# A change to a kernel

A Trainium2 kernel in raw Bass. Each change is traced through the code before it is run; then its result is given, and at the end why.

## The inputs

From the reference program:

~~~python
D_MODEL = 1024
BATCH = 1
SEQ = 512
DEPTH = 2
DEC_BATCH = 8
DEC_SEQ = 8
PAST_LEN = 256
PAGE_SIZE = 128
D_ATTN = D_MODEL // 2
ATTN_HEAD_DIM = 64
N_ATTN_HEADS = D_ATTN // ATTN_HEAD_DIM
ATTN_SCALE = ATTN_HEAD_DIM ** -0.5
D_REC = D_MODEL - D_ATTN
REC_EXPAND = 128
N_REC_HEADS = D_REC // REC_EXPAND
REC_DV = D_REC // N_REC_HEADS
REC_CHUNK = 64
D_FF = 4 * D_MODEL
DILATED_PATTERNS = ((128, 1), (512, 4), (2048, 16))
MAX_WINDOW = max(w for w, _ in DILATED_PATTERNS)
BAND_BLOCK = 128
NUM_BUCKETS = 32
MAX_DISTANCE = MAX_WINDOW
RMS_EPS = 1e-6
NEG_INF = -1e30
MIN_FORGET = 1e-30
IN_COLS = 4 * D_REC + 3 * D_ATTN
kernel_name = "hymba_hgrn2_dilated_swa_decoder_step"
_drawn_inputs = setup_inputs
def setup_inputs(seed: int = 0) -> dict:
    key = jax.random.key(seed)
    ks = jax.random.split(key, 18)
    f32 = jnp.float32
    nrm = lambda k, shape, scale: scale * jax.random.normal(k, shape, f32)
    win = min(MAX_WINDOW, PAST_LEN)
    return {
        "x_prompt": nrm(ks[0], (BATCH, SEQ, D_MODEL), 1.0),
        "x_sample": nrm(ks[1], (DEC_BATCH, DEC_SEQ, D_MODEL), 1.0),
        "state_hgrn": nrm(ks[2], (DEPTH, DEC_BATCH, N_REC_HEADS, REC_EXPAND, REC_DV), 0.5),
        "cache_k": nrm(ks[3], (DEPTH, DEC_BATCH, win, N_ATTN_HEADS, ATTN_HEAD_DIM), 1.0),
        "cache_v": nrm(ks[4], (DEPTH, DEC_BATCH, win, N_ATTN_HEADS, ATTN_HEAD_DIM), 1.0),
        "rel_bias": nrm(ks[5], (NUM_BUCKETS, N_ATTN_HEADS), 0.5),
        "lb_raw": nrm(ks[6], (DEPTH, D_REC), 0.5),
        "w_in": nrm(ks[7], (DEPTH, D_MODEL, IN_COLS), D_MODEL ** -0.5),
        "w_out": nrm(ks[8], (DEPTH, D_MODEL, D_MODEL), D_MODEL ** -0.5),
        "w_up": nrm(ks[9], (DEPTH, D_MODEL, D_FF), D_MODEL ** -0.5),
        "w_down": nrm(ks[10], (DEPTH, D_FF, D_MODEL), D_FF ** -0.5),
        "g_mix_pre": 1.0 + nrm(ks[11], (DEPTH, D_MODEL), 0.02),
        "g_mix_post": 1.0 + nrm(ks[12], (DEPTH, D_MODEL), 0.02),
        "g_mlp_pre": 1.0 + nrm(ks[13], (DEPTH, D_MODEL), 0.02),
        "g_mlp_post": 1.0 + nrm(ks[14], (DEPTH, D_MODEL), 0.02),
        "g_rec_out": 1.0 + nrm(ks[15], (DEPTH, D_REC), 0.02),
        "g_attn_out": 1.0 + nrm(ks[16], (DEPTH, D_ATTN), 0.02),
    }
def setup_inputs(seed=0):
    import zlib
    import numpy as np
    out = dict(_drawn_inputs(seed))
    spreads = {}
    factors = {'g_mix_post': 3.021,
     'g_mlp_pre': 3.179,
     'g_mlp_post': 9.603,
     'g_rec_out': 18.788,
     'g_attn_out': 10.838}
    for name, (base, spread) in spreads.items():
        noise = np.random.default_rng([zlib.crc32(name.encode()), seed]).standard_normal(out[name].shape)
        drawn = base * np.exp(spread * noise) if base else spread * noise
        out[name] = __import__('jax').numpy.asarray(drawn.astype(out[name].dtype))
    for name, factor in factors.items():
        out[name] = (out[name] * factor).astype(out[name].dtype)
    return out
~~~

## The kernel

This version passes the check below. Parts that the changes do not touch are left out, as marked.

~~~python
from collections import namedtuple
from contextlib import ExitStack
import numpy as np
import concourse.bass as bass
from concourse import mybir
F32 = mybir.dt.float32
F32R = mybir.dt.float32r
U8 = mybir.dt.uint8
ALU = mybir.AluOpType
ACT = mybir.ActivationFunctionType
AX = mybir.AxisListType
P = 128
DEPTH, D, FF = 2, 1024, 4096
TP, NB, TB = 512, 8, 8
TS = NB * TB
TT = TP + TS
KC = D // P
HR, HA, DH = 4, 8, 64
HP = HA // 2
PAST = 256
# ... lines 21 to 26 stand in the diff
N_PAR = 4 * KC + HR + HP
NQ = 4
LEVELS, S_LEVELS = 8, 4
BLOCKS = 100
RING = 4
WIDE = (320, 256)
FIRST = (0, 320)
PRO = (64, 0)
TILES = (((64, P), (192, P), (0, TS)), ((0, P), (P, P)))
Out = namedtuple("Out", "n l ph i kind h k tile loads last ev evn")
# ... lines 37 to 41 left out
def phases():
    i_units = []
    for h in range(2):
        units = []
        for kind in ORDER[h]:
            o = KINDS.index(kind)
            if kind in ("I", "V"):
                for pair in range(2):
                    units.append(((4 * o + 2 * pair, 4 * o + 2 * pair + 1),
                                  [(kind, h, pair, t) for t in range(len(TILES[h]))]))
# ... lines 52 to 60 left out
    seq = [("IA", i_units[0]), ("IB", i_units[1][:cut]), ("OA", o_units(0)), ("IB", i_units[1][cut:])]
# ... lines 62 to 70 left out
def schedule():
    outs, loads, lo_on, count = [], [], [], {"a": 0, "d": 0}
    for l in range(DEPTH):
        at = {}
        for ph, units in phases():
            for blocks, made in units:
                mine = tuple(range(len(loads), len(loads) + len(blocks)))
                loads += [l * BLOCKS + b for b in blocks]
                for j, (kind, h, k, tile) in enumerate(made):
# ... lines 80 to 85 left out
def steps_at():
    at = {}
    def put(ph, i, *step):
        at.setdefault((ph, i), []).append(step)
    put("IA", 1, "norm_sum", 3, 1)
    for p in range(6):
        put("IA", 1 + p, "post", 3, 1, p)
    put("IA", 8, "norm_sum", 0, 1)
    for p in range(5):
        put("IA", 9 + p, "pre", 0, 1, p)
    for lv in range(LEVELS):
        for g in range(2):
            put("IA", 9 + 2 * lv + g, "lev", 0, lv, g)
    put("IA", 18, "bias_in", 0, 0)
    put("IA", 18, "bias_in", 0, 1)
    put("IA", 25, "state_in", 0)
# ... lines 102 to 108 stand in the diff
    put("IA", 28, "v_store", 0)
    span = [("IA", i) for i in range(32)] + [("IB", i) for i in range(IB_CUT)]
    for u in range(8):
        put(*span[26 + u], "pv", 0, u)
        put(*span[25 + u], "pt", 0, u)
        put(*span[24 + u], "sc", 0, u)
    put("IA", 26, "bias_in", 0, 2)
    put("IA", 28, "bias_in", 0, 3)
    put("IB", 0, "upd", 0)
    put("IB", 0, "state_in", 1)
    put("IB", 0, "vc_in", 0)
    put("IB", 1, "v_t")
# ... lines 121 to 131 stand in the diff
        put("IB", 4 + 2 * p, "s_pv", p)
        put("IB", 3 + 2 * p, "s_pt", p)
        put("IB", 2 + 2 * p, "s_div", p)
        put("IB", 1 + 2 * p, "s_sc", p)
        if p + 1 < HP:
            put("IB", 1 + 2 * p, "kc_in", p + 1)
            put("IB", 1 + 2 * p, "kc_own", p + 1)
# ... lines 139 to 144 stand in the diff
    put("IB", 16, "a_spr", 0, 1)
    for lv in range(LEVELS):
        for g in range(2):
            i = 10 + max(0, 2 * lv + g - 1)
            put(*(("IB", i) if i < IB_CUT else ("OA", i - IB_CUT)), "lev", 1, lv, g)
    put("OA", 7, "k_t", 1)
    put("IB", 18, "upd", 1)
    put("IB", 18, "norm_sum", 1, 0)
# ... lines 153 to 162 left out
    put("IB", 25, "r_sum", 1)
    put("IB", 27, "r_spr", 1, 0)
    put("U0A", 0, "r_spr", 1, 1)
    put("U0A", 0, "state_out")
    span = [("U0A", i) for i in range(8)] + [("D0A", i) for i in range(8)]
    for u in range(8):
        put(*span[3 + u], "pv", 1, u)
        put(*span[2 + u], "pt", 1, u)
        put(*span[1 + u], "sc", 1, u)
    put("U0A", 3, "bias_in", 1, 2)
    put("U0A", 5, "bias_in", 1, 3)
    put("D0A", 3, "a_sq", 1)
    put("D0A", 4, "a_sum", 1)
    put("D0A", 6, "a_spr", 1, 0)
    put("D0A", 7, "a_spr", 1, 1)
# ... lines 178 to 190 left out
def steps_of(at, o):
# ... lines 192 to 207 left out
    if o.l == 0 and o.ph == "IA":
# ... lines 209 to 225 left out
def rel_buckets(dist):
    exact = NBUCKET // 2
    d = np.maximum(dist, exact).astype(np.float32)
    large = exact + (np.log(d / exact) / np.float32(np.log(MAXDIST / exact)) * (NBUCKET - exact)).astype(np.int32)
    return np.where(dist < exact, dist, np.minimum(large, NBUCKET - 1))
def constants():
    eye = np.eye(P, dtype=np.float32)
    row = np.arange(P)
    sums = (row[:, None] // DH == np.arange(32)[None] % 2)
    spread = (row[:, None] % 32 == np.arange(P)[None] // DH)
    seq_of_tok = (row % TS // TB)[:, None] == np.arange(NB)[None]
    pair, seq, head, tok = row // 32, row // 16 % 2, row // TB % 2, row % TB
    head_of_row = head[:, None] == np.arange(2)[None]
# ... lines 239 to 245 stand in the diff
        h = 1 << (lv - 1)
        t = r // h * 2 * h + h + r % h
        masks.append((s // (2 * h) == t // (2 * h)) & (s // h % 2 == 0))
    masks = np.stack(masks, 1).astype(np.uint8)
    dist = 511 - np.arange(NREL)
    count = sum(((dist >= 0) & (dist % d == 0) & (dist <= w)).astype(int) for w, d in WINDOWS)
    rel = np.zeros((NBUCKET + 1, NREL), np.float32)
    rel[rel_buckets(np.maximum(dist, 0)), np.arange(NREL)] = 8.0 * (count > 0)
    rel[NBUCKET] = np.where(count > 0, 8.0 * np.log(np.maximum(count, 1)), NEG)
    return cst, masks, rel
# ... lines 256 to 263 left out
def build(nc, xT, w, par, lbr, relb, s0, kcT, vc, cst_d, msk_d, rel_d, yT, sp_o, kT_o, v_o, ss_o, rel_row, rel_scr):
    ctx = ExitStack()
    at = [1152]
    def place(name, shape, dt=F32, offset=None):
        size = int(np.prod(shape[1:])) * (1 if dt == U8 else 4)
        if offset is None:
            offset = at[0]
            at[0] += (size + 31) // 32 * 32
        return nc.alloc_sbuf_tensor_at(name, list(shape), dt, offset=offset)
# ... lines 273 to 277 left out
    hh, hl, reg, key, vt, va = [], [], [], [], [], []
    for h in range(2):
        n = WIDE[h]
        for tiles, starts, name, shape, dt in ((hh, o_hh, "h_high", [P, KC, n], F32R), (hl, o_hl, "h_rest", [P, KC, n], F32R),
                                               (reg, o_reg, "reg", [P, 24, n], F32), (key, o_key, "key", [P, HP, n], F32),
                                               (vt, o_vt, "v_tok", [P, 3 - h, 512], F32),
# ... lines 284 to 286 left out
            if tiles is vt and h:
                at[0] += 4 * HP * TB
    o_f = at[0]
    at[0] += 4096
    f2 = [place(f"f_tot2_{h}", [P, HR, WIDE[h] // 2], offset=o_f) for h in range(2)]
    f4 = [place(f"f_tot4_{h}", [P, HR, WIDE[h] // 4], offset=o_f + 8 * WIDE[h]) for h in range(2)]
    f_small = [[place(f"f_tot{8 << i}_{h}", [P, HR, (WIDE[h] if i == 0 else 256) // (8 << i)]) for i in range(5)]
               for h in range(2)]
    states = place("states", [P, HR, 3, P])
    kts = place("ks_tok", [P, HR // 2 * P])
# ... lines 297 to 307 stand in the diff
    ts_new = place("ts_new", [P, HP * (TS + 2 * TB)])
    prm = place("prm", [P, DEPTH, N_PAR])
    lb = place("lb", [P, DEPTH, HR])
    lbc = place("lbc", [P, 2, HR])
    lbi = place("lb_inv", [P, DEPTH, HR])
    eps = place("eps", [P, 1])
    mx = place("mx", [P, 16])
    den = place("den", [P, 2 * HA])
    den2 = place("den2", [P, 2 * HA])
    rn = place("head_norm", [P, WIDE[0]])
    assert at[0] <= 229344, at[0]
    ident = cst[:, 0:P]
    head_spread = cst[:, P:2 * P]
    seq_mask = cst[:, 256:264]
# ... lines 322 to 327 stand in the diff
    qq = [reg[h][:, 4:8, :] for h in range(2)]
    qa = [reg[h][:, 8:12, :] for h in range(2)]
    gg = [reg[h][:, 12:16, :] for h in range(2)]
    kb = [reg[h][:, 16:20, :] for h in range(2)]
    sc = [place(f"sc{h}", [P, HR, 256], offset=part(h, 20)) for h in range(2)]
    scs = place("scs", [P, HR // 2, TS], offset=part(0, 20) + 4096)
    acc = [reg[h][:, 0:8, :] for h in range(2)]
    uh = [place(f"u_high{h}", [P, KC, WIDE[h]], F32R, offset=part(h, 8)) for h in range(2)]
    ul = [place(f"u_rest{h}", [P, KC, WIDE[h]], F32R, offset=part(h, 16)) for h in range(2)]
    o_raw, o_sq, ao = fz, qq, qa
    kt = [place("k_tok0", [P, HR, 2, P], offset=part(1, 20)), place("k_tok1", [P, HR, 2, P], offset=part(0, 16))]
    a_sq = [place(f"att_sq{h}", [P, HP, WIDE[h]], offset=o_vt[h]) for h in range(2)]
    s_in = [place(f"s_in{a}", [P, NB, P], offset=o)
            for a, o in enumerate((o_f, o_hh[0], part(1, 12), part(1, 20)))]
    v_exp = place("v_exp", [P, NB, P], offset=o_hl[0])
    kc = [place(f"kc{s}", [P, HP, PAST + TB], offset=o) for s, o in enumerate((part(0, 16), o_vt[1]))]
    vcs = [[place(f"vc{i}{s}", [P, 2, 512], offset=o) for s, o in enumerate(two)]
           for i, two in enumerate(((o_hh[0] + 16 * WIDE[0], o_hl[0] + 16 * WIDE[0]), (o_va[1], part(1, 8))))]
    mo = [place(f"mo{i}", [P, 2, P], offset=o_key[1] + 2048 * i) for i in range(2)]
    prob = [place("prob0", [P, 2, 256], offset=o_key[1]), place("prob1", [P, 2, 512], offset=o_hh[1] + 4096)]
    pt = [place("prob_t0", [P, 2, 256], offset=o_key[1] + 2048), place("prob_t1", [P, 2, 512], offset=o_hl[1] + 4096)]
    bias = [[place(f"bias0_{s}", [P, 2, 256], offset=o_va[1] + 2048 * s) for s in range(2)],
            [place(f"bias1_{s}", [P, 2, 512], offset=o) for s, o in enumerate((o_vt[0], o_f))]]
    rel_sb = place("rel_sb", [P, NREL], offset=o_key[1])
    rel_r = place("rel_r", [P, NREL], offset=o_vt[1])
    rel_l = place("rel_l", [P, HA], offset=o_vt[1] + 4 * NREL)
    ps = ctx.enter_context(nc.psum_tensor("ps", [P, 8, 512], F32))
# ... lines 355 to 361 stand in the diff
             "ss_done", "ss_max", "sp_exp", "sp_norm", "sp_t", "spt_there", "spv_done", "mo_set", "sel_done", "so_there",
             "a_sq", "a_den", "a_ms", "a_root", "a_inv", "a_spr", "a_scaled", "a_hi", "a_lo",
             "sq", "ssq", "n_ms", "n_root", "n_inv", "nap", "x_even", "x_odd", "h_hi", "h_even", "h_odd",
             "u_sq", "u_set", "dv", "st_out", "k_out", "v_out", "y_out"]
    S = {n: ctx.enter_context(nc.semaphore(n)) for n in names}
    outs, loads = schedule()
    at_slot = steps_at()
# ... lines 369 to 371 left out
    for o in outs:
        free_at[o.n] = o.last
        for v in o.last:
# ... lines 375 to 387 left out
    def pro(h, c=None):
        return slice(PRO[h], PRO[h] + 256) if c is None else slice(PRO[h] + c * P, PRO[h] + c * P + P)
    def tot(h, lv):
        return (fz[h], f2[h][:], f4[h][:])[lv] if lv < 3 else f_small[h][lv - 3][:]
    def level_of(h, lv, g):
# ... lines 393 to 395 left out
        cols = slice(0, WIDE[h]) if all_ else pro(h)
        src = tot(h, lv - 1)
        skip = TS // 8 if lv == 4 and h == 0 else 0
        f = src[:, 2 * g:2 * g + 2, skip:skip + 2 * n].rearrange("p a (n two) -> p a n two", two=2)
        return s, n, cols, f
    heads = [slice(2 * g, 2 * g + 2) for g in range(2)]
    with nc.Block() as block:
        @block.sync
        def _(sp):
# ... lines 405 to 410 left out
            for v in range(RING):
                load(v)
                if v == 0:
                    sp.dma_start(cst[:], cst_d).then_inc(S["c_in"], 16)
# ... lines 415 to 430 left out
            def rel_tab(l, n):
                b, h = n // HA, n % HA
                rows = slice(32 * (h // 2) + 16 * b + TB * (h % 2), 32 * (h // 2) + 16 * b + TB * (h % 2) + TB)
                if n == 0:
                    sp.wait_ge(S["tab_in"], 16)
                sp.dma_start(ts_cache[rows, :], bass.AP(rel_scr, h * NREL + 255, [[HA * NREL - 1, TB], [1, PAST]]))\
# ... lines 437 to 440 left out
            def state_in(l, a):
                sp.wait_ge(S["blk"], by[l, "IA", 25 if a in (0, 2) else 31].n + 1)
# ... lines 443 to 449 left out
                sp.dma_start(s_in[a][:].rearrange("p b v -> p (b v)"),
                             s0[l * HR + a:l * HR + a + 1].rearrange("o p b v -> p (o b v)")).then_inc(S[f"s0_in{a}"], 16)
            def s_upd(l, q):
                if q % 2 == 0:
                    return
                sp.wait_ge(S["s_new"], 8 * l + 2 * q + 2)
                for a in (q // 2, q // 2 + 2):
                    sp.dma_start(ss_o[l * HR + a:l * HR + a + 1].rearrange("o p b v -> p (o b v)"),
                                 s_in[a][:].rearrange("p b v -> p (b v)")).then_inc(S[f"s_out{q // 2}"], 16)
# ... lines 459 to 477 left out
            def kc_in(l, p):
                if p:
                    sp.wait_ge(S["ss_done"], HP * l + p)
                else:
                    sp.wait_ge(S["k_t"], 4 * l + 2)
# ... lines 483 to 485 left out
            def vc_in(l, p):
                if p > 1:
                    sp.wait_ge(S["spv_done"], HP * l + p - 1)
                else:
                    sp.wait_ge(S["blk"], by[l, "IA", 31].n + 1)
# ... lines 491 to 500 left out
            def v_store(l, h):
# ... lines 502 to 505 left out
                if h == 0:
                    sp.dma_start(v_o[l:l + 1, TP:TT, :].rearrange("o p n -> p (o n)"), va[0][0:TS, 2, :]).then_inc(S["v_out"], 16)
# ... lines 508 to 530 left out
        def _(pool):
# ... lines 532 to 542 left out
            def lev(l, h, lv, g):
# ... lines 544 to 547 left out
                if lv == 1:
                    if h and g == 0:
                        pool.wait_ge(S["s_out0"], 32 * l + 32)
# ... lines 551 to 557 left out
            def wide(l, i):
                if i == 0:
                    pool.wait_ge(S["v_there"], l + 1)
                    pool.wait_ge(*evicted(l, "I", 0, 1, 2))
                else:
                    pool.wait_ge(S["su_done"], 4 * l + 2)
                V.tensor_tensor(v_exp[:], vt[0][:, 2, i * P:i * P + P].unsqueeze(1).broadcast_to([P, NB, P]),
                                seq_mask.unsqueeze(2).broadcast_to([P, NB, P]), ALU.mult).then_inc(S["v_wide"], 1)
            def s_upd(l, q):
                if q == 1:
                    wide(l, 1)
            def kc_own(l, p):
                if p:
                    pool.wait_ge(S["ss_done"], HP * l + p)
                else:
                    pool.wait_ge(S["k_t"], 4 * l + 2)
                    pool.wait_ge(*evicted(l, "K", 0, HP - 1))
                for s in range(2):
                    c = TB * (2 * p + s)
                    V.tensor_copy(kc[s][:, :, PAST:PAST + TB], key[0][:, :, c:c + TB]).then_inc(S["k_own"], 1)
            def r_spr(l, h, g):
# ... lines 579 to 582 left out
            def a_spr(l, h, g):
# ... lines 584 to 594 left out
        def _(act):
            A = nc.scalar
            def high(v):
                act.wait_ge(S[f"w_in{v % RING}"], 16 * (v // RING + 1))
                A.activation(whi[:, v % RING], raw[:, v % RING], ACT.Copy).then_inc(S["w_hi"], 1)
            def square(m, c, src, n):
# ... lines 601 to 604 left out
                A.activation(sqs[:, c % 2, 0:n], src, ACT.Square).then_inc(S["sq"], 1)
# ... lines 606 to 612 left out
            def norm_sum(l, k, h):
# ... lines 614 to 617 left out
                A.activation(every[:, 0:WIDE[h]], ps[:, 7, 0:WIDE[h]], ACT.Sqrt, bias=eps[:], scale=1.0 / D)\
# ... lines 619 to 628 left out
            def pre(l, k, h, p):
# ... lines 630 to 632 left out
                for c in (2 * p, 2 * p + 1):
                    act.wait_ge(S["nap"], 8 * m + c + 1)
                    A.activation(hh[h][:, c, :], acc[h][:, c, :], ACT.Copy).then_inc(S["h_hi"], 1)
# ... lines 636 to 638 left out
            def evict(o):
# ... lines 640 to 642 left out
                if o.kind == "F":
                    A.activation(kb[o.h][:, o.k, :], src, ACT.Sigmoid, scale=-1.0)
                    A.activation(fz[o.h][:, o.k, :], src, ACT.Sigmoid).then_inc(S["ev_a"], 1)
                elif o.kind in ("Q", "G", "U"):
# ... lines 647 to 649 left out
                    if o.kind == "U":
                        A.activation(tmp[:, s, 0:n], src, ACT.Relu).then_inc(S["ev_a"], 1)
                        ups[0] += 1
                        uses[s] = (S["u_sq"], ups[0])
                    else:
                        A.activation(tmp[:, s, 0:n], src, ACT.Sigmoid).then_inc(S["gate"], 1)
                        gates[0] += 1
                        uses[s] = (S["ev_d"], o.evn)
                elif o.kind in ("I", "V"):
# ... lines 659 to 661 left out
                    dst = (vt if o.kind == "I" else va)[o.h]
                    A.activation(dst[0:rows, o.tile, 256 * o.k:256 * o.k + 256], ps[0:rows, o.n % GEMM_BANKS, 0:256],
                                 ACT.Copy).then_inc(S["ev_a"], 1)
                elif o.kind == "QA":
                    A.activation(qa[o.h][:, o.k, :], src, ACT.Copy).then_inc(S["ev_a"], 1)
                elif o.kind == "K":
                    if o.l and o.k == 0:
                        act.wait_ge(S["k_out"], 32 * o.l)
                    A.activation(key[o.h][:, o.k, :], src, ACT.Copy).then_inc(S["ev_a"], 1)
                elif o.kind == "O":
                    square(norm_no(o.l, 1, o.h), o.k, src, n)
                    A.activation(acc[o.h][:, o.k, :], src, ACT.Copy).then_inc(S["ev_a"], 1)
            def after(o):
                n = WIDE[o.h]
                if o.kind == "U":
# ... lines 677 to 681 left out
                    A.activation(tmp[:, 2 + k % 2, 0:n], tmp[:, s, 0:n], ACT.Square)
                    A.activation(uh[o.h][:, o.k, :], tmp[:, s, 0:n], ACT.Square).then_inc(S["u_sq"], 1)
                elif o.kind == "D" and o.tile == NQ - 1:
                    act.wait_ge(S["ev_d"], o.evn)
                    square(norm_no(o.l, 3, o.h), o.k, acc[o.h][:, o.k, :], n)
            def k_t(l, h):
                for g in range(2):
                    act.wait_ge(S["k_t"], 4 * l + 2 * h + g + 1)
                    A.activation(kt[h][:, heads[g]], ps[:, 3 + g, :].rearrange("p (a c n) -> p a c n", a=2, c=2), ACT.Copy)\
                        .then_inc(S["k_there"], 1)
                    if g == 1 and h == 0:
# ... lines 693 to 708 stand in the diff
            def r_sum(l, h):
                n = WIDE[h]
                act.wait_ge(S["r_ms"], 2 * l + h + 1)
                if l or h:
                    act.wait_ge(S["a_spr"], 8 * l + 4 * h)
                A.activation(rn[:, 0:n], ps[:, 2, 0:n], ACT.Sqrt, bias=eps[:], scale=1.0 / P).then_inc(S["r_root"], 1)
            def r_spr(l, h, g):
                k = 4 * l + 2 * h + g
                act.wait_ge(S["r_scaled"], k + 1)
                if g == 0:
                    if h == 0:
                        act.wait_ge(S["s_out1"], 32 * l + 32)
                    else:
                        act.wait_ge(S["blk"], by[l, "IB", 27].n + 1)
                A.activation(hh[h][:, heads[g], :], o_sq[h][:, heads[g], :], ACT.Copy).then_inc(S["r_hi"], 1)
            def sc_(l, h, u):
# ... lines 725 to 728 left out
                for s in range(2):
                    ins = A.activation(prob[h][:, s, 0:k], prob[h][:, s, 0:k], ACT.Exp, bias=mx[:, 4 + o + s:5 + o + s],
                                       scale=0.125, accum_out=den[:, c + s:c + s + 1])
                ins.then_inc(S["p_exp"], 1)
            def pt_(l, h, u):
# ... lines 734 to 739 left out
                A.activation(pt[h][:, :, 0:k], src, ACT.Copy).then_inc(S["pt_there"], 1)
            def pv(l, h, u):
# ... lines 742 to 744 left out
                A.activation(ao[h][:, u // 2, pro(h, u % 2)], src, ACT.Copy).then_inc(S["ao_there"], 1)
            def s_sc(l, p):
                act.wait_ge(S["ss_max"], 4 * (HP * l + p) + 4)
                A.activation(ps_s[:], ps_s[:], ACT.Exp, bias=mx[:, 1:2], scale=0.125,
                             accum_out=mx[:, 2:3]).then_inc(S["sp_exp"], 1)
            def s_pt(l, p):
                act.wait_ge(S["sp_t"], HP * l + p + 1)
                A.activation(pts[:, 0:2 * P], ps[:, 6, 0:256], ACT.Copy)
                A.activation(pts[0:TS, 2 * P:3 * P], ps[0:TS, 6, 256:384], ACT.Copy).then_inc(S["spt_there"], 1)
            def s_sel(l, p):
                act.wait_ge(S["sel_done"], HP * l + p + 1)
                A.activation(ao[0][:, :, 16 * p:16 * p + 16], ps[:, 7, 0:64].rearrange("p (j t) -> p j t", j=HP), ACT.Copy)\
                    .then_inc(S["so_there"], 1)
            def a_sq_(l, h):
# ... lines 759 to 761 left out
                A.activation(a_sq[h][:], ao[h], ACT.Square).then_inc(S["a_sq"], 1)
            def a_sum(l, h):
                act.wait_ge(S["a_ms"], 2 * l + h + 1)
                act.wait_ge(S["r_spr"], 8 * l + 4 * h + 4)
                if h == 0:
                    A.activation(rn[:, 0:TS], ps[:, 2, 0:TS], ACT.Sqrt, bias=eps[:], scale=1.0 / DH)
                A.activation(rn[:, pro(h)], ps[:, 2, pro(h)], ACT.Sqrt, scale=1.0 / DH).then_inc(S["a_root"], 1)
            def a_spr(l, h, g):
                k = 4 * l + 2 * h + g
                act.wait_ge(S["a_scaled"], 2 * k + 2)
                A.activation(hh[h][:, HR + 2 * g:HR + 2 * g + 2, :], a_sq[h][:, heads[g], :], ACT.Copy).then_inc(S["a_hi"], 1)
# ... lines 773 to 775 left out
            high(0)
            norm_sum(0, 0, 0)
            high(1)
            for p in range(4):
                pre(0, 0, 0, p)
            high(2)
            high(3)
# ... lines 783 to 790 stand in the diff
                if o.kind == "U":
                    after(o)
                for v in free_at[o.n]:
                    if v + RING < n_loads:
                        act.wait_ge(S["blk"], o.n + 1)
                        high(v + RING)
                if o.kind == "D":
# ... lines 798 to 800 left out
        def _(pe):
            held = {}
            def take(*keys):
                for k in keys:
                    if k in held:
                        pe.wait_ge(*held[k])
            def gemm(o):
# ... lines 808 to 811 left out
                take(bank)
                hi, lo = (uh[h], ul[h]) if o.kind == "D" else (hh[h], hl[h])
                slot = o.loads[0] % RING
                for c in range(KC):
                    if (o.ph, o.i) in ready:
                        ready[o.ph, o.i](o, c)
                    for i, (wt, xt) in enumerate(((wlo, hi), (whi, lo), (whi, hi))):
                        flags = dict(start=(c == 0 and i == 0), stop=(c == KC - 1 and i == 2))
                        if o.kind in ("I", "V"):
                            t0, rows = TILES[h][o.tile]
                            last = pe.matmul(ps[0:rows, bank, 0:256].rearrange("p (s n) -> p s n", s=2),
                                             xt[:, c, t0:t0 + rows], wt[:, slot:slot + 2, c, :], **flags)
                        else:
                            last = pe.matmul(ps[:, bank, 0:n], wt[:, slot, c, :], xt[:, c, :], **flags)
                last.then_inc(S["blk"], 1)
                held[bank] = (S["ev_" + o.ev], o.evn)
# ... lines 828 to 831 left out
            def mixed(o, c):
                pe.wait_ge(S["r_lo" if c < HR else "a_lo"], 4 * o.l + 2 * o.h + c % 4 // 2 + 1)
# ... lines 834 to 839 left out
            ready = {("IA", 0): normed, ("IB", 0): normed, ("OA", 0): mixed, ("OB", 0): mixed, ("U0A", 0): normed,
                     ("U0B", 0): normed, ("D0A", 0): upped, ("D0B", 0): upped, ("D1A", 0): upped, ("D1B", 0): upped,
                     ("D2", 0): upped, ("D2", 1): upped, ("D3A", 0): upped, ("D3B", 0): upped}
            def norm_sum(l, k, h):
                m = norm_no(l, k, h)
                pe.wait_ge(S["ssq"], 7 * m + 7)
                take(7)
                pe.matmul(ps[:, 7, 0:WIDE[h]], ones[:], ssq[:, 0:WIDE[h]], start=True, stop=True).then_inc(S["n_ms"], 1)
                held[7] = (S["n_root"], m + 1)
            def rel(l):
                pe.wait_ge(S["c_in"], 64)
                pe.wait_ge(S["one_set"], 3)
                for n, cols in enumerate((slice(0, 512), slice(512, NREL))):
                    pe.matmul(ps[0:HA, 5 + n, 0:cols.stop - cols.start], rel_l[0:NBUCKET + 1, :],
                              rel_r[0:NBUCKET + 1, cols], start=True, stop=True).then_inc(S["rel_mm"], 1)
                    held[5 + n] = (S["rel_cp"], n + 1)
            def lev(l, h, lv, g):
# ... lines 857 to 866 left out
                take(bank)
# ... lines 868 to 873 left out
                for i in range(2):
                    a = 2 * g + i
                    for c in range(2):
                        o0 = (2 * i + c) * n
                        last = pe.matmul(to(ps[:, bank, o0:o0 + n]), kb[h][:, a, pro(h, c)], right(qq[h][:, a, pro(h, c)]),
                                         start=True, stop=True)
                if h == 0 and lv < S_LEVELS:
                    n = n // 2
                    take(5 + g)
                    held[5 + g] = (S["q_up"], 16 * k + 2 * lv + g + 1)
                    for i in range(2):
                        a, o0 = 2 * g + i, i * n
                        last = pe.matmul(to(ps[TS * g:TS * g + TS, 5 + g, o0:o0 + n]), kb[0][:, a, 0:TS], right(qq[0][:, a, 0:TS]),
                                         start=True, stop=True)
                last.then_inc(S["lv"], 1)
                held[bank] = (S["q_up"], 16 * k + 2 * lv + g + 1)
            def k_t(l, h):
                k = 2 * l + h
                for g in range(2):
                    pe.wait_ge(S["k_up"], 14 * k + 12 + g + 1)
                    take(3 + g)
                    for i in range(2):
                        for c in range(2):
                            o0 = (2 * i + c) * P
                            last = pe.transpose(ps[:, 3 + g, o0:o0 + P], kb[h][:, 2 * g + i, pro(h, c)], ident)
                    n = 5 * l + 3 * h + g + 1
                    held[3 + g] = (S["k_there"], n)
                    if g == 1 and h == 0:
                        take(2)
                        for a in range(HR):
                            r, o0 = TS * (a // 2), a % 2 * P
                            last = pe.matmul(ps[r:r + TS, 2, o0:o0 + P], kb[0][:, a, 0:TS], ident, start=True, stop=True)
                        held[2] = (S["k_there"], 5 * l + 3)
                    last.then_inc(S["k_t"], 1)
            def upd(l, h):
                for g in range(2):
                    pe.wait_ge(S["k_there"], 5 * l + 3 * h + g + 1)
                    take(3 + g)
                    for i in range(2):
                        a = 2 * g + i
                        for c in range(2):
                            o0 = (2 * i + c) * P
                            last = pe.matmul(ps[:, 3 + g, o0:o0 + P], kt[h][:, a, c, :], vt[h][:, c, a * P:a * P + P],
                                             start=True, stop=True)
                    last.then_inc(S["u_done"], 1)
                    held[3 + g] = (S["st_done"], 8 * l + 4 * h + 2 * g + 2)
            def out(l, h):
                k = 2 * l + h
                for g in range(2):
                    pe.wait_ge(S["q_up"], 16 * k + 14 + g + 1)
                    pe.wait_ge(S["st_done"], 8 * l + 4 * h + 2 * g + 2)
                    take(3 + g)
                    for i in range(2):
                        a = 2 * g + i
                        for c in range(2):
                            o0 = (2 * i + c) * P
                            prev = 2 * h + c - 1
                            last = pe.matmul(ps[:, 3 + g, o0:o0 + P], vt[h][:, c, a * P:a * P + P],
                                             sc[h][:, a, c * P:c * P + P], start=True, stop=(prev < 0))
                            if prev >= 0:
                                last = pe.matmul(ps[:, 3 + g, o0:o0 + P], states[:, a, prev % 3, :],
                                                 qq[h][:, a, pro(h, c)], start=False, stop=True)
                    last.then_inc(S["o_done"], 1)
# ... lines 937 to 965 stand in the diff
                for m in range(2):
                    r = slice(TS * m, TS * m + TS)
                    last = pe.matmul(ps[:, 3 + m, :].rearrange("p (b v) -> p b v", b=4), kts[r, i * P:i * P + P],
# ... lines 969 to 976 stand in the diff
                for a in range(HR):
                    last = pe.matmul(ps[32 * a:32 * a + 32, 2, 0:WIDE[h]], ones[:, 0:32], o_sq[h][:, a, :], start=True, stop=True)
                last.then_inc(S["r_ms"], 1)
                held[2] = (S["r_root"], 2 * l + h + 1)
            def r_spr(l, h, g):
                pe.wait_ge(S["r_inv"], 2 * l + h + 1)
                take(3, 4)
                for i in range(2):
                    a = 2 * g + i
                    pe.matmul(ps[:, 3 + i, 0:WIDE[h]], ones[32 * a:32 * a + 1, :], rn[32 * a:32 * a + 1, 0:WIDE[h]],
                              start=True, stop=True).then_inc(S["r_spr"], 1)
                    held[3 + i] = (S["r_mul"], 8 * l + 4 * h + a + 1)
            def sc_(l, h, u):
# ... lines 990 to 993 left out
                take(5, 6)
                spans = [(0, min(i + 1, 2), key[0], 64)] + ([(2, i - 1, key[1], 0)] if i >= 2 else [])
                for b0, nb, src, c0 in spans:
                    for s in range(2):
                        r = slice(DH * s, DH * s + DH)
                        last = pe.matmul(ps[:, 5 + s, b0 * P:(b0 + nb) * P], qa[h][r, j, pro(h, u % 2)],
                                         src[r, j, c0:c0 + nb * P], start=True, stop=True)
                last.then_inc(S["s_done"], 1)
                held[5], held[6] = (S["s_max"], 3 * n + 1), (S["s_max"], 3 * n + 2)
            def pt_(l, h, u):
                n, i = unit(l, h, u), 2 * h + u % 2
                pe.wait_ge(S["p_exp"], n + 1)
                take(7) if h == 0 else take(3, 4)
                for s in range(2):
                    for j in range(i + 1):
                        dst = ps[:, 7, (s * (i + 1) + j) * P:(s * (i + 1) + j + 1) * P] if h == 0 else \
                            ps[:, 3 + s, j * P:j * P + P]
                        last = pe.transpose(dst, prob[h][:, s, j * P:j * P + P], ident)
                last.then_inc(S["p_t"], 1)
                for b in ((7,) if h == 0 else (3, 4)):
                    held[b] = (S["pt_there"], n + 1)
            def pv(l, h, u):
# ... lines 1016 to 1019 left out
                take(2 if h == 0 else 7)
                bank, c0 = (2 if h == 0 else 7), 0
                for j in range(i + 1):
                    for s in range(2):
                        a = 2 * jj + s
                        last = pe.matmul(ps[DH * s:DH * s + DH, bank, c0:c0 + P], va[j // 2][:, j % 2, a * DH:a * DH + DH],
                                         pt[h][:, s, j * P:j * P + P], start=(j == 0), stop=(j == i))
                last.then_inc(S["pv_done"], 1)
                held[bank] = (S["ao_there"], n + 1)
            def s_sc(l, p):
                n = HP * l + p
                pe.wait_ge(S["qb"], n + 1)
                take(5)
# ... lines 1033 to 1035 left out
                pe.wait_ge(S["k_own"], 2 * n + 2)
                for s in range(2):
                    for j in range(HP):
                        last = pe.matmul(ps[32 * j:32 * j + 32, 5, 0:PAST + TB], q[:, s, j, :], kc[s][:, j, :],
                                         start=(s == 0), stop=(s == 1))
                last.then_inc(S["ss_done"], 1)
                held[5] = (S["ss_max"], 4 * n + 2)
            def s_pt(l, p):
                n = HP * l + p
                pe.wait_ge(S["sp_norm"], n + 1)
                take(6)
                for k2 in range(2):
                    pe.transpose(ps[:, 6, k2 * P:k2 * P + P], ps_s[:, k2 * P:k2 * P + P], ident)
                pe.transpose(ps[0:TS, 6, 256:384], ps_s[:, PAST:PAST + TS], ident).then_inc(S["sp_t"], 1)
                held[6] = (S["spt_there"], n + 1)
            def s_pv(l, p):
# ... lines 1052 to 1055 left out
                take(7)
                for s in range(2):
# ... lines 1058 to 1062 left out
                    for j in range(HP):
                        q0 = 2 * P + 32 * j
                        last = pe.matmul(ps[32 * j:32 * j + 32, 7, P * s:P * s + P], pts[0:TS, q0:q0 + 32],
                                         va[0][0:TS, 2, P * j:P * j + P], start=False, stop=True)
                last.then_inc(S["spv_done"], 1)
                held[7] = (S["mo_set"], n + 1)
            def s_sel(l, p):
                n = HP * l + p
                pe.wait_ge(S["mo_set"], n + 1)
                take(7)
                for s in range(2):
                    dst = ps[:, 7, 0:TS].rearrange("p (j s t) -> p j s t", j=HP, s=2)[:, :, s, :]
                    last = pe.matmul(dst, mo[p % 2][:, s, :], tok_sel[s].rearrange("p (j t) -> p j t", j=HP), start=True, stop=True)
                last.then_inc(S["sel_done"], 1)
                held[7] = (S["so_there"], n + 1)
            def a_sum(l, h):
                pe.wait_ge(S["a_sq"], 2 * l + h + 1)
                pe.wait_ge(S["a_den"], 2 * l + h + 1)
                take(2)
                for j in range(HP):
                    pe.matmul(ps[32 * j:32 * j + 32, 2, 0:WIDE[h]], head_sum, a_sq[h][:, j, :], start=True, stop=False,
                              skip_group_check=True)
                for c in range(2):
                    for j in range(HP):
                        c0 = HA * c + 2 * j
                        last = pe.matmul(ps[32 * j:32 * j + 2, 2, pro(h, c)], den2[:, c0:c0 + 2], ident,
                                         start=False, stop=(c == 1), skip_group_check=True)
                last.then_inc(S["a_ms"], 1)
                held[2] = (S["a_root"], 2 * l + h + 1)
            def a_spr(l, h, g):
                pe.wait_ge(S["a_inv"], 2 * l + h + 1)
                take(5, 6)
                for i in range(2):
                    j = 2 * g + i
                    r = slice(32 * j, 32 * j + 2)
                    pe.matmul(ps[:, 5 + i, 0:WIDE[h]], head_spread[r, :], rn[r, 0:WIDE[h]], start=True, stop=True)\
                        .then_inc(S["a_spr"], 1)
                    held[5 + i] = (S["a_scaled"], 8 * l + 4 * h + 2 * g + i + 1)
# ... lines 1101 to 1108 stand in the diff
        @block.vector
        def _(dve):
            V = nc.vector
            own = Steps(dve, S["dv"])
            def rest(v):
                dve.wait_ge(S["w_hi"], v + 1)
                V.tensor_tensor(wlo[:, v % RING], raw[:, v % RING], whi[:, v % RING].bitcast(F32),
                                ALU.subtract).then_inc(S["w_lo_d"], 1)
# ... lines 1117 to 1134 left out
            def post(l, k, h, p):
# ... lines 1136 to 1138 left out
                cols = slice(FIRST[h], FIRST[h] + n)
# ... lines 1140 to 1153 left out
            def pre(l, k, h, p):
                m, n = norm_no(l, k, h), WIDE[h]
                gain = prm[:, l, KC * k:KC * k + KC]
                cols = slice(FIRST[h], FIRST[h] + n)
# ... lines 1158 to 1172 left out
            def evict(o):
                n = WIDE[o.h]
                src = ps[:, o.n % GEMM_BANKS, 0:n]
                if o.kind in ("Q", "G"):
                    n_gate[0] += 1
                    if o.kind == "G" and o.h and o.k == 0:
                        dve.wait_ge(S["s_out0"], 32 * o.l + 32)
                    dve.wait_ge(S["gate"], n_gate[0])
                    dst = (qq if o.kind == "Q" else gg)[o.h][:, o.k, :]
# ... lines 1182 to 1240 left out
            def lev(l, h, lv, g):
# ... lines 1242 to 1247 left out
                if lv == 0:
                    if h and g == 0:
                        dve.wait_ge(S["s_out1"], 32 * l + 32)
# ... lines 1251 to 1275 left out
            def upd(l, h):
                for a in range(HR):
                    g, o0 = a // 2, a % 2 * 256
# ... lines 1279 to 1298 left out
            def s_upd(l, q):
                i, half = q // 2, q % 2
                dve.wait_ge(S["su_done"], 4 * l + q + 1)
                for m, a in enumerate((i, i + 2)):
                    s = s_in[a][:, 4 * half:4 * half + 4, :]
                    V.tensor_tensor(s, s, f_small[0][0][:, a, 4 * half:4 * half + 4].unsqueeze(2).broadcast_to([P, 4, P]), ALU.mult)\
                        .then_inc(S["s_dec"], 1)
                for m, a in enumerate((i, i + 2)):
                    n = 8 * l + 2 * q + m + 1
                    s = s_in[a][:, 4 * half:4 * half + 4, :]
                    dve.wait_ge(S["s_dec"], n)
                    V.tensor_tensor(s, s, ps[:, 3 + m, :].rearrange("p (b v) -> p b v", b=4), ALU.add).then_inc(S["s_new"], 1)
            def r_sum(l, h):
# ... lines 1312 to 1314 left out
            def r_spr(l, h, g):
                gain = prm[:, l, 4 * KC:4 * KC + HR]
                k = 4 * l + 2 * h + g
                for i in range(2):
                    a = 2 * g + i
                    dve.wait_ge(S["r_spr"], 2 * k + i + 1)
# ... lines 1321 to 1323 left out
                if g == 0:
                    dve.wait_ge(*evicted(l, "G", h, HR - 1))
# ... lines 1326 to 1340 left out
            def sc_(l, h, u):
# ... lines 1342 to 1355 left out
            def s_sc(l, p):
# ... lines 1357 to 1375 left out
            def s_pv(l, p):
# ... lines 1377 to 1385 left out
            def a_sq_(l, h):
# ... lines 1387 to 1390 left out
            def a_sum(l, h):
# ... lines 1392 to 1394 left out
            def a_spr(l, h, g):
                gain = prm[:, l, 4 * KC + HR:4 * KC + HR + HP]
                for i in range(2):
                    j = 2 * g + i
                    n = 8 * l + 4 * h + j
                    dve.wait_ge(S["a_spr"], n + 1)
# ... lines 1401 to 1410 left out
            V.tensor_tensor(lb[:], lb[:], lbc[:, 0:1, :].broadcast_to([P, DEPTH, HR]), ALU.subtract).then_inc(S["lb_set"], 1)
# ... lines 1412 to 1423 left out
def kernel(x_prompt, x_sample, state_hgrn, cache_k, cache_v, rel_bias, lb_raw, w_in, w_out, w_up, w_down,
# ... lines 1425 to 1442 left out
    cst, masks, rel = constants()
# ... lines 1444 to 1472 left out
~~~

## The check

Each version is built for the chip and then run in the instruction-level simulator with its race detector on. The run must end, and the outputs must be finite and agree with the reference within bounds. A version can fail by a data race, a semaphore race, a deadlock, NaN or inf, wrong values, a read of memory that it has not written, or a refusal by the build. The simulator fills memory that was never written with NaN and refuses most reads of bytes that still belong to an earlier tile.

## Change 1, to the kernel above

~~~diff
--- before.py
+++ after.py
@@ -21,6 +21,7 @@
 NEG = -1.0e30
 EPS = 1.0e-6
 MIN_FORGET = 1.0e-30
+S_HEADS = (0, 2, 1, 3)
 WINDOWS = ((128, 1), (512, 4), (2048, 16))
 NBUCKET, MAXDIST = 32, 2048
 NREL = 640
@@ -102,7 +103,7 @@
     put("IA", 25, "state_in", 2)
     put("IA", 20, "q_big", 0)
     put("IA", 20, "k_store", 0)
-    put("IA", 26, "k_t", 0)
+    put("IA", 25, "k_t", 0)
     put("IA", 26, "q_big", 1)
     put("IA", 27, "kc_in", 0)
     put("IA", 27, "kc_own", 0)
@@ -121,11 +122,12 @@
     put("IB", 2, "wide", 0)
     put("IB", 1, "state_in", 3)
     put("IB", 2, "out", 0)
-    for q in range(4):
-        put("IB", 3 + q, "s_upd", q)
-    put("IB", 7, "r_sum", 0)
-    put("IB", 8, "r_spr", 0, 0)
-    put("IB", 9, "r_spr", 0, 1)
+    put("IB", 2, "s_rd", 0)
+    for e in range(HR):
+        put("IB", 3 + e, "s_o", e)
+        if e + 1 < HR:
+            put("IB", 3 + e, "s_rd", e + 1)
+        put("IB", 3 + e, "s_upd", e)
     put("IB", 0, "vc_in", 1)
     for p in range(HP):
         put("IB", 5 + 2 * p, "s_sel", p)
@@ -139,6 +141,9 @@
         if p + 2 < HP:
             put("IB", 4 + 2 * p, "vc_in", p + 2)
             put("IB", 2 + 2 * p, "q_big", p + 2)
+    put("IB", 7, "r_sum", 0)
+    put("IB", 8, "r_spr", 0, 0)
+    put("IB", 9, "r_spr", 0, 1)
     put("IB", 12, "a_sq", 0)
     put("IB", 13, "a_sum", 0)
     put("IB", 15, "a_spr", 0, 0)
@@ -239,7 +244,8 @@
     col = np.arange(HP * TB)[None]
     tok_of_row = (pair[:, None] == col // TB) & (tok[:, None] == col % TB)
     tok_of_row = np.concatenate([tok_of_row & (seq == i)[:, None] for i in range(2)], 1)
-    cst = np.concatenate([eye, spread, seq_of_tok, sums, tok_of_row, head_of_row], 1).astype(np.float32)
+    own_token = (row[:, None] % 32 == np.arange(32)[None]) & (pair[:, None] == np.arange(32)[None] // TB)
+    cst = np.concatenate([eye, spread, seq_of_tok, sums, tok_of_row, head_of_row, own_token], 1).astype(np.float32)
     s, r = np.arange(P)[:, None], np.arange(P // 2)[None]
     masks = []
     for lv in range(1, LEVELS):
@@ -297,11 +303,12 @@
     qbig = place("qbig", [P, 2, 2, HP, 32])
     ps_s = place("probs_s", [P, PAST + TS])
     pts = place("probs_st", [P, 3 * P])
+    s_tok = place("s_tok", [P, 2 * P])
     sqs = place("squares", [P, 2, WIDE[0]])
     ssq = place("square_sum", [P, WIDE[0]])
     every = place("norm_every", [P, WIDE[0]])
     tmp = place("tmp", [P, 4, WIDE[0]])
-    cst = place("cst", [P, 362])
+    cst = place("cst", [P, 394])
     ones = place("ones", [P, P])
     masks = place("masks", [P, LEVELS - 1, P // 2], U8)
     ts_cache = place("ts_cache", [P, PAST])
@@ -322,6 +329,7 @@
     head_sum = cst[:, 264:296]
     tok_sel = [cst[:, 296 + 32 * i:328 + 32 * i] for i in range(2)]
     head_mask = cst[:, 360:362]
+    own_token = cst[:, 362:394]
     def part(h, first):
         return o_reg[h] + 4 * WIDE[h] * first
     fz = [reg[h][:, 0:4, :] for h in range(2)]
@@ -355,7 +363,7 @@
     names = ["x_part0", "x_part1", "x_part2", "x_part3", "x_in1", "c_in", "l_in", "p_in", "one_set", "lb_set", "lb_exp", "rel_mm", "rel_cp", "row_in", "tab_in",
              "ts_in", "w_in0", "w_in1", "w_in2", "w_in3", "w_hi", "w_lo_p", "w_lo_d", "blk", "ev_a", "ev_d",
              "f_set", "gate", "lv", "q_up", "k_up", "k_t", "k_there", "u_done", "st_done", "o_done", "o_there",
-             "v_wide", "su_done", "s_dec", "s_new", "s0_in0", "s0_in1", "s0_in2", "s0_in3", "s_out0", "s_out1", "v_t", "v_there", "k_own", "own_done",
+             "v_wide", "su_done", "s_dec", "s_new", "s0_in0", "s0_in1", "s0_in2", "s0_in3", "s_out0", "s_out1", "v_t", "v_there", "k_own", "own_done", "s_rd", "tok_there", "s_o",
              "r_ms", "r_root", "r_inv", "r_spr", "r_mul", "r_scaled", "r_hi", "r_lo",
              "qb", "s_done", "s_max", "p_exp", "p_t", "pt_there", "pv_done", "ao_there",
              "b_in00", "b_in01", "b_in10", "b_in11", "kc_in0", "kc_in1", "vc_in00", "vc_in01", "vc_in10", "vc_in11",
@@ -693,16 +701,19 @@
                         A.activation(kts[:], ps[:, 2, 0:2 * P], ACT.Copy).then_inc(S["k_there"], 1)
             def v_t(l):
                 act.wait_ge(S["v_t"], l + 1)
-                A.activation(vt[0][TS:P, 2, 0:2 * P], ps[TS:P, 2, 0:2 * P], ACT.Copy).then_inc(S["v_there"], 1)
+                A.activation(vt[0][TS:P, 2, 0:2 * P], ps[TS:P, 6, 0:2 * P], ACT.Copy).then_inc(S["v_there"], 1)
             def out(l, h):
                 for g in range(2):
                     act.wait_ge(S["o_done"], 4 * l + 2 * h + g + 1)
                     src = ps[:, 3 + g, :].rearrange("p (a t) -> p a t", a=2)
                     A.activation(o_raw[h][:, heads[g], pro(h)], src, ACT.Copy)
                     A.activation(o_sq[h][:, heads[g], pro(h)], src, ACT.Square).then_inc(S["o_there"], 1)
-            def s_upd(l, q):
-                if q == 3:
-                    act.wait_ge(S["su_done"], 4 * l + 4)
+            def s_rd(l, e):
+                act.wait_ge(S["s_rd"], HR * l + e + 1)
+                A.activation(s_tok[:], ps[:, 2, 256:512], ACT.Copy).then_inc(S["tok_there"], 1)
+            def s_o(l, e):
+                if e == HR - 1:
+                    act.wait_ge(S["s_o"], HR * l + HR)
                     src = ps[:, 2, 0:256].rearrange("p (a t) -> p a t", a=HR)
                     A.activation(o_raw[0][:, :, 0:TS], src, ACT.Copy)
                     A.activation(o_sq[0][:, :, 0:TS], src, ACT.Square).then_inc(S["o_there"], 1)
@@ -783,8 +794,8 @@
             act.wait_ge(S["lb_set"], 2)
             A.activation(lb[:], lb[:], ACT.Exp).then_inc(S["lb_exp"], 1)
             table = {"x_sq": x_sq, "norm_sum": norm_sum, "post": post, "pre": pre, "k_t": k_t, "v_t": v_t, "out": out,
-                     "s_upd": s_upd, "r_sum": r_sum, "r_spr": r_spr, "sc": sc_, "pt": pt_, "pv": pv, "s_sc": s_sc, "s_pt": s_pt,
-                     "s_sel": s_sel, "a_sq": a_sq_, "a_sum": a_sum, "a_spr": a_spr}
+                     "s_rd": s_rd, "s_o": s_o, "r_sum": r_sum, "r_spr": r_spr, "sc": sc_, "pt": pt_, "pv": pv, "s_sc": s_sc,
+                     "s_pt": s_pt, "s_sel": s_sel, "a_sq": a_sq_, "a_sum": a_sum, "a_spr": a_spr}
             for o in outs:
                 if o.kind != "D":
                     evict(o)
@@ -937,29 +948,38 @@
                     held[3 + g] = (S["o_there"], 5 * l + 3 * h + g + 1)
             def v_t(l):
                 pe.wait_ge(*evicted(l, "I", 0, 1, 2))
+                take(6)
+                pe.matmul(ps[TS:P, 6, 0:2 * P], ident[0:TS, 0:TS], vt[0][0:TS, 2, 2 * P:4 * P], start=True, stop=True)\
+                    .then_inc(S["v_t"], 1)
+                held[6] = (S["v_there"], l + 1)
+            def s_rd(l, e):
+                a = S_HEADS[e]
+                pe.wait_ge(S[f"s0_in{a}"], 16 * (l + 1))
                 take(2)
-                pe.matmul(ps[TS:P, 2, 0:2 * P], ident[0:TS, 0:TS], vt[0][0:TS, 2, 2 * P:4 * P], start=True, stop=True)\
-                    .then_inc(S["v_t"], 1)
-                held[2] = (S["v_there"], l + 1)
+                for g in range(2):
+                    for i in range(4):
+                        last = pe.matmul(ps[32 * i:32 * i + 32, 2, 256 + P * g:256 + P * g + P], qq[0][:, a, 32 * g:32 * g + 32],
+                                         s_in[a][:, 4 * g + i, :], start=True, stop=True)
+                last.then_inc(S["s_rd"], 1)
+                held[2] = (S["tok_there"], HR * l + e + 1)
+            def s_o(l, e):
+                a = S_HEADS[e]
+                r = slice(TS * (a // 2), TS * (a // 2) + TS)
+                take(2)
+                if e:
+                    pe.wait_ge(S["own_done"], HR * l + e)
+                pe.matmul(ps[:, 2, a * TS:a * TS + TS], vt[0][r, 2, a % 2 * P:a % 2 * P + P], scs[r, a % 2, :],
+                          start=True, stop=False, skip_group_check=True).then_inc(S["own_done"], 1)
+                for g in range(2):
+                    o0 = a * TS + 32 * g
+                    last = pe.matmul(ps[:, 2, o0:o0 + 32], s_tok[:, P * g:P * g + P], own_token, start=False, stop=True,
+                                     skip_group_check=True)
+                last.then_inc(S["s_o"], 1)
+                held[2] = (S["o_there"], 5 * l + 3)
+                if e < HR - 1:
+                    held.pop(2)
             def s_upd(l, q):
                 i, half = q // 2, q % 2
-                pair = (i, i + 2)
-                if half == 0:
-                    for a in pair:
-                        pe.wait_ge(S[f"s0_in{a}"], 16 * (l + 1))
-                    take(2)
-                    held.pop(2, None)
-                for m, a in enumerate(pair):
-                    if half == 0:
-                        r = slice(TS * m, TS * m + TS)
-                        if m or i:
-                            pe.wait_ge(S["own_done"], 4 * l + 2 * i + m)
-                        pe.matmul(ps[:, 2, a * TS:a * TS + TS], vt[0][r, 2, i * P:i * P + P], scs[r, i, :],
-                                  start=(m == 0), stop=False, skip_group_check=True).then_inc(S["own_done"], 1)
-                    for b in range(4 * half, 4 * half + 4):
-                        c = b * TB
-                        pe.matmul(ps[:, 2, a * TS + c:a * TS + c + TB], s_in[a][:, b, :], qq[0][:, a, c:c + TB],
-                                  start=False, stop=(b == NB - 1), skip_group_check=True)
                 pe.wait_ge(S["v_wide"], 2 * l + i + 1)
                 pe.wait_ge(S["k_there"], 5 * l + 3)
                 take(3, 4)
@@ -969,8 +989,6 @@
                                      v_exp[r, 4 * half:4 * half + 4, :], start=True, stop=True)
                     held[3 + m] = (S["s_new"], 8 * l + 2 * q + m + 1)
                 last.then_inc(S["su_done"], 1)
-                if q == 3:
-                    held[2] = (S["o_there"], 5 * l + 3)
             def r_sum(l, h):
                 pe.wait_ge(S["o_there"], 5 * l + (3 if h == 0 else 5))
                 take(2)
@@ -1101,8 +1119,8 @@
             pe.wait_ge(S["one_set"], 2)
             norm_sum(0, 0, 0)
             table = {"norm_sum": norm_sum, "rel": rel, "lev": lev, "k_t": k_t, "v_t": v_t, "upd": upd, "out": out,
-                     "s_upd": s_upd, "r_sum": r_sum, "r_spr": r_spr, "sc": sc_, "pt": pt_, "pv": pv, "s_sc": s_sc, "s_pt": s_pt,
-                     "s_pv": s_pv, "s_sel": s_sel, "a_sum": a_sum, "a_spr": a_spr}
+                     "s_rd": s_rd, "s_o": s_o, "s_upd": s_upd, "r_sum": r_sum, "r_spr": r_spr, "sc": sc_, "pt": pt_, "pv": pv,
+                     "s_sc": s_sc, "s_pt": s_pt, "s_pv": s_pv, "s_sel": s_sel, "a_sum": a_sum, "a_spr": a_spr}
             for o in outs:
                 gemm(o)
                 steps(o, table)
~~~

### Trace

1. Hunks in order.
- `S_HEADS = (0, 2, 1, 3)` is new.
- `k_t` for half 0 moves from ("IA", 26) to ("IA", 25). It touches banks 3, 4, 2, `kt[0]` and `kts`.
- The schedule puts `s_rd` 0 at IB 2, and `s_o` e, `s_rd` e+1, `s_upd` e at IB 3+e. The `r_sum`/`r_spr` puts move below the `p` loop.
- `own_token` is added to `cst`, widened from 362 to 394 columns.
- `s_tok` [P, 256] is new in SBUF.
- Semaphores `s_rd`, `tok_there`, `s_o` are new.
- ACT: `v_t` reads bank 6. `s_rd` copies bank 2 columns 256:512. `s_o` takes over the final copy and square.
- PE: `v_t` moves to bank 6. `s_rd`, `s_o` are new, `s_upd` loses its read half, and the tables gain the two names.

2. Constants. 128+128+8+32+64+2 = 362, so `cst[:, 362:394]` is exactly the appended 32 columns. `row`, `pair` are length 128, giving a [128, 32] block. The load is `sp.dma_start(cst[:], cst_d)`. The declaration of `cst_d` is left out. `rel` has PE wait `c_in` at 64 long before IB. Growth is 1024 bytes for `s_tok` and 128 for `cst` (1472 to 1600 after padding). The full total cannot be formed because some placements are left out; the growth is small.

3. Algebra of the read. For head a, group g, index i, `s_rd` multiplies `qq[0][:, a, 32g:32g+32]` (K=128, M=32) by `s_in[a][:, 4g+i, :]` (K=128, N=128) into rows 32i..32i+31, columns 256+128g onward. Token 32g+t belongs to sequence 4g+t//8, so the wanted row is 32i+t with i = t//8. `own_token` is one where row%32 == t and row//32 == t//8: that row. `s_o` computes `s_tok[:, P*g:...].T @ own_token`, giving [128 values, 32 tokens] at `a*TS+32g`. For g=1, i=3, t=31: row 127, sequence 7, token 63. Correct. All 128 rows and 256 columns are written before ACT copies them, so no NaN meets the zeros of the selector.

4. Own part. Head 2: `r` is 64:128, columns 0:128 of tile 2, `scs[64:128, 0]`. The old loop at i=0, m=1 gave the same. Head 1: rows 0:64, columns 128:256, `scs[0:64, 1]`, equal to the old i=1, m=0. Head 3 likewise.

5. PSUM bits in bank 2. Every `s_o` starts with `start=True` over 64 columns, then two 32-column matmuls with `start=False` into those columns. The Trainium skill's PSUM page states that `first_mm` clears bits, not data, over the bank and quadrants. So after `s_o` 0, the starts in `s_rd` 1 and `s_o` 1 clear head 0's bits, but head 0 is already complete. Does any start fall between an own matmul and its two additions? `s_o` issues the three consecutively; none does. Head 0's data in columns 0:64 survives until ACT copies columns 0:256.

6. Row tiles. Own matmuls of heads 0 and 2 sit on rows 0:64 and 64:128, with the same bank, and the page on PSUM warns about different row tiles colliding. Between them is `pe.wait_ge(S["own_done"], HR*l+e)`: e=1 needs 1, e=2 needs 2, e=3 needs 3, layer 1 needs 5, 6, 7. Four increments a layer match. Neighbouring `s_rd` and selector matmuls use all 128 rows, and MATMULs complete in program order by the same skill.

7. Bank 2 handovers. At IB 1 the last `pv` (u=7, span[33]) leaves `held[2]` = `ao_there`. `s_rd` 0 takes it, then holds `tok_there` 1. `s_o` 0 takes bank 2, so ACT has finished reading it and `s_tok` is filled. Then `held.pop(2)`. Does `s_rd` 1 write unguarded? The only reader of 256:512 was the copy already waited for, and ACT does not read 0:256 until `s_o` 4. Closed. After e=3, `o_there` 5l+3 remains held, which `r_sum` at IB 7 waits on. ACT increments it after `out`'s two, so 5l+3 is right.

8. `s_tok` reuse. ACT's copy for e+1 waits `s_rd` HR*l+e+2, incremented by a PE matmul issued after `s_o` e. PE's in-order completion means the old `s_tok` reads are over. Across layers the same holds.

9. `v_t` on bank 6. Previously `take(2)` on `v_there` also protected `vt[0][64:128, 2]` before the own reads. That wait is now on bank 6; who orders head 2's read? `s_upd` 0 at IB 3 waits `v_wide` 2l+1, and Pool's `wide` first waits `v_there` l+1. `s_o` 1 is at IB 4, after it. Head 0 at IB 3 reads rows 0:64 only, covered by `evicted(l, "I", 0, 1, 2)` in `v_t`. The order 0, 2 puts the upper-row read after that wait. Bank 6 itself: the last `sc_` is at IA 31, `take(6)` waits its `s_max`, and `s_pt` 0 at IB 3 waits `v_there`. No conflict.

10. State buffers. `s_upd` lost `s0_in` waits. At IB 3 PE has done `s_rd` 0 (head 0) and 1 (head 2), each with its wait, before incrementing `su_done`; DVE's multiply of heads 0 and 2 waits `su_done` 4l+1. At IB 5, `s_rd` 2 (IB 4) and `s_rd` 3 (head 3) precede `s_upd` 2, which updates heads 1 and 3. So every read precedes the in-place decay, and every load precedes the update. `qq[0][:, :, 0:64]` is squared over by ACT only after `s_o` HR*l+4, later than all reads. `out` on ACT touches only columns 64:320.

11. Cycles. PE at IB 3: `s_o` 0 needs ACT's IB 2 copy; ACT there waits `o_done` and then `s_rd` 1, both already issued by PE. `s_rd` 1 needs a DMA; `s_upd` 0 needs Pool, `k_there`, and banks 3, 4 freed by `out`. ACT at IB 3 does nothing for `s_o` 0, copies after `s_rd` 2, then `s_pt`. At IB 6, `s_o` 3 needs the IB 5 copy; ACT then waits for `s_o` 4, already issued. No loop. `steps_of` is partly left out, so list order is taken from the puts. Moving `r_sum` behind the `p` puts at IB 7 reorders all engines alike; `r_spr` still waits `s_out1`, whose stores come from IB 6.

12. `k_t` at IA 25. Its last producer is `lev` 7, g=1, at 9+14+1 = 24, and it waits `k_up`. Banks 2, 3, 4 are taken through `held`. `kt[0]` lies at part(1, 20): layer 0's `ul[1]` reads there were matmuls far earlier, and ACT waits `k_t` from PE. `state_in` 3, sharing those bytes, is issued at IB 1, after `upd`; its guard is left out and the `upd` position is unchanged. The first `pv` on bank 2 is still later, at IA 26. Nothing opens.

13. Weighing. No fault stands. The riskiest access is `s_o` 1 reading the upper rows of `vt[0]`, closed by `s_upd` 0's wait on `v_wide` behind Pool's `pool.wait_ge(S["v_there"], l + 1)`. Left-out lines leave a small remainder. The forecast is a pass.

Verdict before the run: it passes the check (chance of passing: 85 in 100).

### Result

The version passed the check. It also gave the right result on a Trainium2 chip.

## Why change 1 passed

A near version failed with a data race:

~~~text
RaceCondition: Single-core race (core 0)
WRITE(s_in2_116) without proper synchronization with prior op READ(s_in2_116) which is PE instruction #1067, but this WRITE is only synchronized with PE instructions through #1063.
Prior Instruction I-6083 :  PE Matmult wait:S[s0_in2]>=16 out=[dt.float32@ps_set+1280:[[4096, 32], [1, 128]]] in=[dt.float32@s_in2_116_set:[[1024, 128], [1, 128]], dt.float32@reg0_55_set+1920:[[7680, 128], [1, 32]]] start_tensor_calc=True stop_tensor_calc=True tile_size=(128, 32) tile_position=(0, 0) 
[cut]
~~~

From that version to this one:

~~~diff
--- before.py
+++ after.py
@@ -123,8 +123,10 @@
     put("IB", 1, "state_in", 3)
     put("IB", 2, "out", 0)
+    put("IB", 2, "s_rd", 0)
     for e in range(HR):
-        put("IB", 2 + e, "s_rd", e)
+        put("IB", 3 + e, "s_o", e)
+        if e + 1 < HR:
+            put("IB", 3 + e, "s_rd", e + 1)
         put("IB", 3 + e, "s_upd", e)
-        put("IB", 3 + e, "s_o", e)
     put("IB", 0, "vc_in", 1)
     for p in range(HP):
~~~

The easiest break is the in-place state update. On DVE, `s_upd` q multiplies `s_in[i]` and `s_in[i + 2]` as soon as `dve.wait_ge(S["su_done"], 4 * l + q + 1)` passes. The new PE `s_upd` no longer reads these buffers, so `su_done` covers the head reads only if they were issued earlier on PE. `S_HEADS = (0, 2, 1, 3)` makes `s_rd` 0 and 1 read heads 0 and 2, and the schedule puts `s_rd` e+1 ahead of `s_upd` e. Both reads therefore precede `s_upd` 0, and heads 1 and 3 are read before `s_upd` 2.

The near version put `s_upd` 0 and `s_o` 0 at IB 3 ahead of `s_rd` 1. Its message shows a PE read of `s_in2` with output at `ps_set+1280`: bank 2, column 256, the first matmul of `s_rd` 1. The write is synchronized only through PE #1063, likely the matmul that raises `su_done`. The three matmuls of `s_o` 0 fit between it and #1067. The writer, not named in what is printed, is likely the DVE decay. In the kernel before the change, the state reads stood inside PE `s_upd`, ahead of its `su_done`. The rule, from code and message: a semaphore orders only work issued before its increment. The near version also had `s_upd` 2 ahead of `s_rd` 3 at IB 5, but the printed message reports only head 2.

The trace in hindsight. The forecast was right. Step 10 decided it: `s_rd` 0 and 1 are issued before `s_upd` 0 raises `su_done`, and `s_rd` 2 and 3 before `s_upd` 2; the near version lacked that order for `s_rd` 1 and `s_rd` 3. Step 13 ranked the upper rows of `vt[0]` as the riskiest access instead; that path is closed as step 9 says, but the near run failed on the state buffers. Step 2's space total and step 12's guard of `state_in` 3 rested on left-out lines, and step 11 took list order from the puts; the simulator pass settles these for the build and the race check.

To carry over. When reads of a buffer are split out of the step whose semaphore releases an in-place overwrite of it, check by the schedule's put order that every such read, for every head the overwrite covers, is issued before that increment.
